# Computing the conformer gate projection directly in channel-major form, with a broadcast RMS scale, instead of turning row-major blocks

A Trainium2 kernel in raw Bass, reviewed for correctness before it was run.

## The reference

~~~python
import jax, jax.numpy as jnp
from jax import lax
import numpy as np
D_MODEL = 2048
BATCH = 1
SEQ = 256
DEPTH = 2
N_MIXERS = 2
N_HEADS = 16
HEAD_DIM = D_MODEL // N_HEADS
ATTN_WIDTH = N_HEADS * HEAD_DIM
MOBA_BLOCK = 256
MOBA_TOPK = 3
Q_CHUNK = 8
ROPE_THETA = 10000.0
CONV_WIDTH = D_MODEL
CONV_K = 31
RMS_EPS = 1e-6
LN_EPS = 1e-5
NEG = -1e30
N_ATTN_LAYERS = (DEPTH + 1) // 2
N_CONV_LAYERS = DEPTH // 2
kernel_name = "hybrid_moba_conformer_sandwich"
def rms_norm(x, g):
    xf = x.astype(jnp.float32)
    y = xf * lax.rsqrt(jnp.mean(xf * xf, axis=-1, keepdims=True) + RMS_EPS)
    return (y * g.astype(jnp.float32)).astype(x.dtype)
def layer_norm(x, g, b):
    xf = x.astype(jnp.float32)
    mu = jnp.mean(xf, axis=-1, keepdims=True)
    var = jnp.mean(jnp.square(xf - mu), axis=-1, keepdims=True)
    y = (xf - mu) * lax.rsqrt(var + LN_EPS)
    return (y * g.astype(jnp.float32) + b.astype(jnp.float32)).astype(x.dtype)
def apply_rope(t):
    s, d = t.shape[2], t.shape[3]
    half = d // 2
    inv_freq = 1.0 / (ROPE_THETA ** (jnp.arange(half, dtype=jnp.float32) * 2.0 / d))
    ang = jnp.arange(s, dtype=jnp.float32)[:, None] * inv_freq[None, :]
    cos, sin = jnp.cos(ang), jnp.sin(ang)
    tf = t.astype(jnp.float32)
    t1, t2 = tf[..., :half], tf[..., half:]
    return jnp.concatenate([t1 * cos - t2 * sin, t2 * cos + t1 * sin], axis=-1).astype(t.dtype)
def moba_attention(q, k, v):
    b, h, s, d = q.shape
    nb = -(-s // MOBA_BLOCK)
    pad = nb * MOBA_BLOCK - s
    kp = jnp.pad(k, ((0, 0), (0, 0), (0, pad), (0, 0)))
    vp = jnp.pad(v, ((0, 0), (0, 0), (0, pad), (0, 0)))
    k_blk = kp.reshape(b, h, nb, MOBA_BLOCK, d)
    v_blk = vp.reshape(b, h, nb, MOBA_BLOCK, d)
    k_mean = jnp.mean(k_blk.astype(jnp.float32), axis=3)
    scale = d ** -0.5
    q_blk = jnp.arange(s) // MOBA_BLOCK
    gate = jnp.einsum('bhsd,bhnd->bhsn', q.astype(jnp.float32), k_mean)
    past = jnp.arange(nb)[None, :] < q_blk[:, None]
    gate = jnp.where(past, gate, NEG)
    kk = min(MOBA_TOPK, nb)
    _, sel = lax.top_k(gate, kk)
    sel_valid = sel < q_blk[:, None]
    b_idx = jnp.arange(b)[:, None, None, None]
    h_idx = jnp.arange(h)[None, :, None, None]
    n_chunks = s // Q_CHUNK
    def chunk(c):
        start = c * Q_CHUNK
        qc = lax.dynamic_slice_in_dim(q, start, Q_CHUNK, axis=2)
        selc = lax.dynamic_slice_in_dim(sel, start, Q_CHUNK, axis=2)
        validc = lax.dynamic_slice_in_dim(sel_valid, start, Q_CHUNK, axis=2)
        j = start // MOBA_BLOCK
        k_own = lax.dynamic_index_in_dim(k_blk, j, axis=2, keepdims=False)
        v_own = lax.dynamic_index_in_dim(v_blk, j, axis=2, keepdims=False)
        k_sel = k_blk[b_idx, h_idx, selc]
        v_sel = v_blk[b_idx, h_idx, selc]
        s_own = jnp.einsum('bhqd,bhkd->bhqk', qc, k_own).astype(jnp.float32) * scale
        s_sel = jnp.einsum('bhqd,bhqnkd->bhqnk', qc, k_sel).astype(jnp.float32) * scale
        qpos = start + jnp.arange(Q_CHUNK)
        kpos = j * MOBA_BLOCK + jnp.arange(MOBA_BLOCK)
        s_own = jnp.where(kpos[None, :] <= qpos[:, None], s_own, NEG)
        s_sel = jnp.where(validc[..., None], s_sel, NEG)
        scores = jnp.concatenate(
            [s_own, s_sel.reshape(b, h, Q_CHUNK, kk * MOBA_BLOCK)], axis=-1)
        p = jax.nn.softmax(scores, axis=-1).astype(v.dtype)
        p_own = p[..., :MOBA_BLOCK]
        p_sel = p[..., MOBA_BLOCK:].reshape(b, h, Q_CHUNK, kk, MOBA_BLOCK)
        return (jnp.einsum('bhqk,bhkd->bhqd', p_own, v_own)
                + jnp.einsum('bhqnk,bhqnkd->bhqd', p_sel, v_sel))
    outs = lax.map(chunk, jnp.arange(n_chunks))
    return outs.transpose(1, 2, 0, 3, 4).reshape(b, h, s, d)
def moba_mixer(hn, w_in, w_out):
    b, s, _ = hn.shape
    proj = hn @ w_in
    q, k, v, z = jnp.split(proj, 4, axis=-1)
    to_heads = lambda t: t.reshape(b, s, N_HEADS, HEAD_DIM).transpose(0, 2, 1, 3)
    q, k, v = apply_rope(to_heads(q)), apply_rope(to_heads(k)), to_heads(v)
    o = moba_attention(q, k, v).transpose(0, 2, 1, 3).reshape(b, s, ATTN_WIDTH)
    return (o * jax.nn.silu(z)) @ w_out
def conformer_mixer(hn, w_in, b_in, w_dw, b_dw, ln_g, ln_b, w_out, b_out):
    proj = hn @ w_in
    ab = proj[..., :2 * CONV_WIDTH] + b_in
    z = proj[..., 2 * CONV_WIDTH:]
    a, g = jnp.split(ab, 2, axis=-1)
    u = a * jax.nn.sigmoid(g)
    u = lax.conv_general_dilated(
        u, w_dw[:, None, :].astype(u.dtype), window_strides=(1,),
        padding=((CONV_K - 1, 0),), dimension_numbers=('NWC', 'WIO', 'NWC'),
        feature_group_count=CONV_WIDTH) + b_dw
    u = jax.nn.silu(layer_norm(u, ln_g, ln_b))
    return (u * jax.nn.silu(z)) @ w_out + b_out
def setup_inputs(seed: int = 0) -> dict:
    key = jax.random.key(seed)
    ks = jax.random.split(key, 16)
    f32 = jnp.float32
    nrm = lambda k, shape, scale: jax.random.normal(k, shape, f32) * scale
    return {
        "x": nrm(ks[0], (BATCH, SEQ, D_MODEL), 1.0),
        "pre_norm_g": 1.0 + nrm(ks[1], (DEPTH, D_MODEL), 0.05),
        "post_norm_g": 1.0 + nrm(ks[2], (DEPTH, D_MODEL), 0.05),
        "attn_w_in": nrm(ks[3], (N_ATTN_LAYERS, D_MODEL, 4 * ATTN_WIDTH), D_MODEL ** -0.5),
        "attn_w_out": nrm(ks[4], (N_ATTN_LAYERS, ATTN_WIDTH, D_MODEL), ATTN_WIDTH ** -0.5),
        "conv_w_in": nrm(ks[5], (N_CONV_LAYERS, D_MODEL, 3 * CONV_WIDTH), D_MODEL ** -0.5),
        "conv_b_in": nrm(ks[6], (N_CONV_LAYERS, 2 * CONV_WIDTH), 0.02),
        "conv_w_dw": nrm(ks[7], (N_CONV_LAYERS, CONV_K, CONV_WIDTH), CONV_K ** -0.5),
        "conv_b_dw": nrm(ks[8], (N_CONV_LAYERS, CONV_WIDTH), 0.02),
        "conv_ln_g": 1.0 + nrm(ks[9], (N_CONV_LAYERS, CONV_WIDTH), 0.05),
        "conv_ln_b": nrm(ks[10], (N_CONV_LAYERS, CONV_WIDTH), 0.02),
        "conv_w_out": nrm(ks[11], (N_CONV_LAYERS, CONV_WIDTH, D_MODEL), CONV_WIDTH ** -0.5),
        "conv_b_out": nrm(ks[12], (N_CONV_LAYERS, D_MODEL), 0.02),
    }
def reference(x, pre_norm_g, post_norm_g, attn_w_in, attn_w_out, conv_w_in, conv_b_in,
              conv_w_dw, conv_b_dw, conv_ln_g, conv_ln_b, conv_w_out, conv_b_out):
    for i in range(DEPTH):
        hn = rms_norm(x, pre_norm_g[i])
        li = i // N_MIXERS
        if i % N_MIXERS == 0:
            y = moba_mixer(hn, attn_w_in[li], attn_w_out[li])
        else:
            y = conformer_mixer(hn, conv_w_in[li], conv_b_in[li], conv_w_dw[li], conv_b_dw[li],
                                conv_ln_g[li], conv_ln_b[li], conv_w_out[li], conv_b_out[li])
        x = x + rms_norm(y, post_norm_g[i])
    return x
_drawn_inputs = setup_inputs
def setup_inputs(seed=0):
    import zlib
    import numpy as np
    out = dict(_drawn_inputs(seed))
    spreads = {}
    factors = {'conv_b_in': 4.332, 'conv_ln_b': 4.847}
    for name, (base, spread) in spreads.items():
        noise = np.random.default_rng([zlib.crc32(name.encode()), seed]).standard_normal(out[name].shape)
        drawn = base * np.exp(spread * noise) if base else spread * noise
        out[name] = __import__('jax').numpy.asarray(drawn.astype(out[name].dtype))
    for name, factor in factors.items():
        out[name] = (out[name] * factor).astype(out[name].dtype)
    return out
~~~

## The kernel before

This version passed the check below.

Parts that the change does not touch are left out, as marked.

~~~python
import numpy as np
from contextlib import ExitStack
import concourse.bass as bass
from concourse import mybir
P = 128
SEQ = 256
D = 2048
MT = SEQ // P
KT = D // P
NCOL = 512
SL_K = 2
SLICES = KT // SL_K
RING = 4
LOADS = 4
G = 4
NG = D // NCOL
HALF = 64
TAPS = 31
PAD = TAPS - 1
UW = PAD + SEQ
SCALE = float(P) ** -0.5
RMS_EPS = 1e-6
LN_EPS = 1e-5
S_QKVZ = 0
S_OUT0 = S_QKVZ + 4 * NG * SLICES
S_AG = S_OUT0 + NG * SLICES
S_Z = S_AG + 2 * NG * SLICES
S_OUT1 = S_Z + NG * SLICES
V_PRE0, V_PRE1, V_BA, V_BG, V_BDW, V_LNG, V_LNB = range(0, 7 * KT, KT)
NPRE = 2 * KT
NVEC = 5 * KT
ROOT_AT = 27
STAT_AT = 25
ROWS_AT = (7, 9, 11, 23)
LEAD = 2
SPLIT_AFTER = ((), (), (2,), (3,), (4, 5), (6,), (7, 8), (9,))
FINE = 2
SQUARES_AFTER = (1, 2, 3, 5)
STAGED = 4
OUT_PARTS = ([slice(c, c + NCOL) for c in range(0, D, NCOL)],
             [slice(0, 768), slice(768, 1408), slice(1408, 1792), slice(1792, D)])
BLK = 32
BIASED_AT = {(0, 20): 1, (1, 14): 2, (2, 9): 3, (3, 5): 4, (4, 2): 5, (4, 26): 6, (5, 22): 7}
GLU_AT = {(0, 25): 1, (1, 19): 2, (2, 14): 3, (3, 10): 4, (4, 7): 5, (5, 1): 6, (5, 27): 7}
OUT1_ORDER = tuple([(n, k + i) for k in (0, 2, 4, 6) for n in (0, 1) for i in (0, 1)]
                   + [(n, i) for n in (2, 3) for i in range(SLICES)])
OUT1_LAST = (13, 15, 23, 31)
OUT1_POOL = 10
FINAL_AT = (0, 4, 8, 10)
SILU_AT = (1, 6)
OUT0_ORDER = tuple([(n, i) for n in (0, 1, 2) for i in range(6)] + [(n, i) for n in (0, 1, 2) for i in (6, 7)]
                   + [(3, i) for i in range(SLICES)])
OUT0_LAST = (19, 21, 23, 31)
OUT0_EVICT = (23, 25, 27)
TURN_Q, TURN_K = 15, 24
SCORES_AT = 26
TURN_P, VALUES_AT, GATE_ROWS_AT, TURN_U, SPLIT_U = 2, 4, 7, 8, 13
DW_ROWS = TAPS * KT // 4
def build(nc, x, pre_g, post_g, w_in0, w_out0, w_in1, b_in, w_dw, b_dw, ln_g, ln_b, w_out1, b_out,
          rope_cos, rope_sin, identity, causal, out):
    f32, f32r = mybir.dt.float32, mybir.dt.float32r
    ALU, ACT, AX = mybir.AluOpType, mybir.ActivationFunctionType, mybir.AxisListType
    ctx = ExitStack()
    with ctx:
        def sem(name):
            return ctx.enter_context(nc.semaphore(name))
        arena = ctx.enter_context(nc.sbuf_tensor("arena", [P, 207 * 256], f32))
        KB = 1024
# ... lines 69 to 78 left out
        w_hi = at("w_hi", 32 * KB, [P, RING, SL_K, NCOL], f32r)
        w_lo = at("w_lo", 48 * KB, [P, RING, SL_K, NCOL], f32r)
        xrow = at("xrow", 64 * KB, [P, MT, D])
        A = 80 * KB
        xT_hi = at("xT_hi", A, [P, KT, SEQ], f32r)
        xT_lo = at("xT_lo", A + 16 * KB, [P, KT, SEQ], f32r)
        gpost0 = at("gpost0", A, [P, D])
        B = 112 * KB
        uT_hi = at("uT_hi", B, [P, KT, SEQ], f32r)
        uT_lo = at("uT_lo", B + 16 * KB, [P, KT, SEQ], f32r)
        c_row = at("c_row", B, [P, MT, D])
        brow = at("brow", B + 16 * KB, [P, 2 * D])
        z_row1 = at("z_row1", B + 16 * KB, [P, MT, D])
        y1 = at("y1", B, [P, MT, D])
        zT = at("zT", B, [P, KT - G, SEQ])
        gpost1 = at("gpost1", A + 16 * KB, [P, D])
        bout = at("bout", A + 24 * KB, [P, D])
        Dr = 144 * KB
        q_row = at("q_row", Dr, [P, MT, NCOL])
        k_row = at("k_row", Dr + 4 * KB, [P, MT, NCOL])
        rope_t = at("rope_t", Dr + 8 * KB, [P, MT, NCOL])
        qT = at("qT", Dr + 12 * KB, [P, G, SEQ])
        kT = at("kT", Dr + 16 * KB, [P, G, SEQ])
        probs = at("probs", Dr + 20 * KB, [P, G, 3 * P])
        junk0 = at("junk0", Dr + 12 * KB, [P, NCOL])
        y0 = at("y0", Dr, [P, MT, D])
        ag_row = at("ag_row", Dr, [P, 2, MT, NCOL])
        sig = at("sig", Dr + 8 * KB, [P, 2, 2, SEQ])
        u_pad = at("u_pad", Dr + 12 * KB, [P, KT, UW])
        junk2 = at("junk2", B, [P, NCOL])
        yg1 = at("yg1", A, [P, MT, D])
        vT_hi = at("vT_hi", Dr, [P, KT, SEQ], f32r)
        vT_lo = at("vT_lo", Dr + 16 * KB, [P, KT, SEQ], f32r)
        C = 176 * KB
        v_row = at("v_row", C, [P, MT, NCOL])
        z_row = at("z_row", C + 4 * KB, [P, MT, NCOL])
        u_row = at("u_row", C + 8 * KB, [P, MT, NCOL])
        pT = at("pT", C + 12 * KB, [P, G, 3 * P])
        cT = at("cT", C, [P, KT, SEQ])
        uT = at("uT", C + 27 * KB, [P, G, SEQ])
        junk1 = at("junk1", C + 16 * KB, [P, NCOL])
        vec_rows = at("vec_rows", C, [NVEC, P])
        dw_rows = at("dw_rows", C + 512, [DW_ROWS, 4, P])
        pre_rows = at("pre_rows", C + 2 * KB + 512, [NPRE, P])
        vec = at("vec", C + 20 * KB, [P, NPRE + NVEC])
        taps = at("taps", C + 20 * KB + 512, [P, TAPS * KT])
        cos_t = at("cos_t", C + 22 * KB + 512, [P, MT, P])
        sin_t = at("sin_t", C + 23 * KB + 512, [P, MT, P])
        ident = at("ident", C + 24 * KB + 512, [P, P])
        mask = at("mask", C + 25 * KB, [P, P])
        small = at("small", C + 25 * KB + 512, [P, 128])
        idle = at("idle", C + 26 * KB + 512, [P, P], mybir.dt.bfloat16)
        ssq = small[:, 2:10].rearrange("p (m n) -> p m n", m=MT)
# ... lines 132 to 146 left out
        acc = ctx.enter_context(nc.psum_tensor("acc", [P, 2, MT, NCOL], f32))
        X = [ctx.enter_context(nc.psum_tensor(f"X{i}", [P, NCOL], f32)) for i in range(4)]
# ... lines 149 to 200 left out
        conv_step = sem("conv_step")
        conv_done = sem("conv_done")
        masked = sem("masked")
        cR_done = sem("cR_done")
        c_ready = sem("c_ready")
        bn_ready = sem("bn_ready")
        mv_ready = sem("mv_ready")
        var_ready = sem("var_ready")
        rstd_ready = sem("rstd_ready")
        stat_ready = sem("stat_ready")
        centred = sem("centred")
        norm_ready = sem("norm_ready")
        zT_done = sem("zT_done")
        z_turned = sem("z_turned")
        silu_ready = sem("silu_ready")
        t_ready = sem("t_ready")
        vhi_ready, vlo_ready = sem("vhi_ready"), sem("vlo_ready")
        y_ready = sem("y_ready")
        yg_ready = sem("yg_ready")
        o_ready = sem("o_ready")
        row0_done = sem("row0_done")
        part_ready = sem("part_ready")
        row1_done = sem("row1_done")
        stored = sem("stored")
        def conv_bank(e):
            return X[1 + e % 2]
# ... lines 227 to 229 left out
        def cols(w):
            return w.rearrange("(t p) n -> p t n", p=P)
        def rounds(first, it, per, s):
            in_loop = first == S_AG and not isinstance(it, int)
            shift = RING if in_loop or first + s >= S_AG + RING else 0
# ... lines 235 to 253 left out
        def _(sp):
            def load(first, it, per, j, w, col, k_group=None):
                u = first // 2 + j
                slot = u % LOADS
                if first or not isinstance(it, int) or it or j >= LOADS:
                    for i in (0, 1):
                        sp.wait_ge(lo_ready[(2 * u + i) % RING],
                                   rounds(first - 2 * LOADS, it, per, 2 * j + i))
                kg = j % 4 if k_group is None else k_group
# ... lines 263 to 269 left out
            def w_load(n, first, last, done):
                k = 2 * SL_K * n
                sp.dma_start(raw[:, n, first:last + 1], wv[:, k + first:k + last + 1, 0:NCOL]).then_inc(done, 16)
            sp.dma_start(ident[:], identity).then_inc(ident_in, 16)
            x_load(0, 0)
            w_load(0, 0, 0, tile_in[0])
# ... lines 276 to 301 left out
            for j in range(16):
                n, part = OUT0_ORDER[2 * j]
                load(S_OUT0, 0, 32, j, w_out0[0], n * NCOL, part // 2)
                if j == 3:
                    sp.wait_ge(w_used[RING - 1], rounds(S_OUT0, 0, 0, -1))
                    sp.dma_start(gpost0[:], post_g[0:1].to_broadcast([P, D])).then_inc(gpost0_in, 16)
            def pair_load(i, j):
                    u = S_AG // 2 + j
                    for r in (0, 1):
                        old = 2 * j + r - 2 * LOADS
                        if not isinstance(i, int):
                            sp.wait_ge(lo_ready[old % RING], rounds(S_AG, i, 16, old))
                        elif 0 <= old < RING:
                            sp.wait_ge(first_lo[old], 1)
                        else:
                            sp.wait_ge(lo_ready[old % RING], rounds(S_AG - 2 * LOADS, 0, 16, 2 * j + r))
                    kg = j % 4
                    for e in (0, 1):
# ... lines 320 to 323 left out
            for j in range(8):
                pair_load(0, j)
                if j == 6:
                    sp.wait_ge(w_used[RING - 1], rounds(S_OUT0, 0, 0, 4 * SLICES - 1))
                    sp.dma_start(brow[:], b_in[0:1].to_broadcast([P, 2 * D])).then_inc(bias_in, 16)
            with sp.Fori(1, NG) as i:
                for j in range(8):
# ... lines 331 to 334 left out
            for j in range(16):
                n, part = OUT1_ORDER[2 * j]
                load(S_OUT1, 0, 32, j, w_out1[0], n * NCOL, part // 2)
                if j == 5:
                    sp.wait_ge(w_used[RING - 1], rounds(S_OUT1, 0, 0, -1))
                    sp.dma_start(gpost1[:], post_g[1:2].to_broadcast([P, D])).then_inc(bcast1_in, 16)
                    sp.dma_start(bout[:], b_out[0:1].to_broadcast([P, D])).then_inc(bcast1_in, 16)
            ov = out.rearrange("b (m p) n -> p (b m) n", p=P)
            n = 0
# ... lines 344 to 350 left out
        def _(pe):
            def row_products(first, s, m, hi, lo):
# ... lines 353 to 360 left out
                return last
            def slice_products(first, it, per, s, hi, lo, place=None, banks=None):
                slot = s % RING
                block_no, part = place or (s // SLICES, s % SLICES)
                par = (first // SLICES + block_no) % 2
                pe.wait_ge(lo_ready[slot], rounds(first, it, per, s))
                order = [(i, m) for i in range(SL_K) for m in range(MT)]
                for n, (i, m) in enumerate(order):
                    k = SL_K * part + i
                    rows = slice(m * P, (m + 1) * P)
                    a = banks[m][:] if banks else acc[:, par, m]
                    nc.tensor.matmul(a, hi[:, k, rows], w_hi[:, slot, i], start=(k == 0), stop=False)
                    nc.tensor.matmul(a, hi[:, k, rows], w_lo[:, slot, i], start=False, stop=False)
                    last = nc.tensor.matmul(a, lo[:, k, rows], w_hi[:, slot, i], start=False,
                                            stop=(k == KT - 1))
                last.then_inc(w_used[slot], 1)
            def pair_T(rows, bank, tile):
                for i in range(2):
                    for m in range(MT):
                        last = nc.tensor.transpose(bank[:, i * SEQ + m * P:i * SEQ + (m + 1) * P],
                                                   rows[:, m, (tile + i) * P:(tile + i + 1) * P], ident[:])
                return last
            def row_T(h, m):
                pe.wait_ge(x1_ready[m], h + 1)
                for i in range(2):
                    last = nc.tensor.transpose(X[h % 4][:, i * SEQ + m * P:i * SEQ + (m + 1) * P],
                                               xrow[:, m, (2 * h + i) * P:(2 * h + i + 1) * P], ident[:])
                last.then_inc(xT_done, 1)
            def acc_free(b):
                o = b - 2
                if 0 <= o < 32:
                    pe.wait_ge(rows_out, o + 1)
                if 16 <= o < 20:
                    pe.wait_ge(acc_read, o - 15)
                if o >= 32:
                    pe.wait_ge(y_ready, MT * (o - 31))
            def input_T(layer, h):
# ... lines 398 to 413 left out
                else:
                    pair_T(xrow, X[h % 4], 2 * h).then_inc(xT_done, 1)
            def staged_products(h):
                slot = h % RING
# ... lines 418 to 421 left out
                for p, (xs, ws, needs) in enumerate(passes):
                    for which, count in needs:
                        pe.wait_ge(which, count)
                    for i in range(SL_K):
                        k = SL_K * h + i
                        for m in range(MT):
                            last = nc.tensor.matmul(acc[:, 0, m], xs[:, k, m * P:(m + 1) * P],
                                                    ws[:, slot, i], start=(k == 0 and p == 0), stop=False)
                last.then_inc(w_used[slot], 1)
            def tile_products(t):
                slot = t // 2
# ... lines 433 to 442 left out
                if t % 2:
                    last.then_inc(w_used[slot], 1)
            def first_block():
                tile_products(0)
# ... lines 447 to 529 left out
            for s in last_slices:
                pe.wait_ge(lo_ready[s % RING], rounds(S_OUT0, 0, 0, s))
                last = row_products(S_OUT0, s, 0, uT_hi, uT_lo)
            last.then_inc(row0_done, 1)
            for s in last_slices:
                if s == last_slices[-1]:
                    pe.wait_ge(ulo_ready, NG)
                    row_T(0, 0)
                    row_T(1, 0)
                row_products(S_OUT0, s, 1, uT_hi, uT_lo).then_inc(w_used[s % RING], 1)
            acc_free(20)
            def first_rows(h, m):
# ... lines 542 to 567 left out
            def conv_input_pair(h, buf, first):
                pe.wait_ge(glu_ready, h + 1)
                if not first:
                    pe.wait_ge(upad_ready, h)
                pair_T(ag_row[:, buf], X[0], 0).then_inc(agT_done, 1)
            def two_blocks(i, first):
                for s in range(SLICES if first else 0, 2 * SLICES):
                    if s % SLICES == 0:
                        if first:
                            acc_free(20 + s // SLICES)
                        else:
                            pe.wait_ge(rows_out, 20 + 2 * i + s // SLICES - 1)
                    slice_products(S_AG, i, 16, s, xT_hi, xT_lo)
                    if s == 3 and not first:
                        conv_input_pair(2 * i - 1, 1, False)
                    if s == (9 if first else 11):
                        conv_input_pair(2 * i, 0, first)
            two_blocks(0, True)
            with pe.Fori(1, NG) as i:
                two_blocks(i, False)
            def conv_rows(j):
                pe.wait_ge(conv_done, G * (j + 1))
                if j:
                    pe.wait_ge(c_ready, MT * j)
                else:
                    pe.wait_ge(upad_ready, 2 * NG)
                for m in range(MT):
                    for c in range(G):
                        last = nc.tensor.transpose(X[3 - 3 * m][:, c * P:(c + 1) * P],
                                                   cT[:, G * j + c, m * P:(m + 1) * P], ident[:])
                    last.then_inc(cR_done, 1)
            def statistics_wide():
                pe.wait_ge(rstd_ready, 1)
                for i, stat in enumerate((mv[:, :, 0], rstd)):
                    for m in range(MT):
                        last = nc.tensor.matmul(X[1][:, i * SEQ + m * P:i * SEQ + (m + 1) * P],
                                                stat[:, m:m + 1].to_broadcast([P, P]), ident[:],
                                                start=True, stop=True)
                last.then_inc(stat_ready, 1)
            def last_gate_T():
                pe.wait_ge(rows_out, 28 + NG)
                for b in range(2):
                    last = pair_T(z_row1, X[2 + b], G * (NG - 1) + 2 * b)
                last.then_inc(zT_done, 1)
            for s in range(4 * SLICES):
                if s % SLICES == 0:
                    acc_free(28 + s // SLICES)
                slice_products(S_Z, 0, 0, s, xT_hi, xT_lo)
                if s == 3:
                    conv_input_pair(2 * NG - 1, 1, False)
                if s in ROWS_AT:
                    conv_rows(ROWS_AT.index(s))
                if s == STAT_AT:
                    statistics_wide()
            for s in range(4 * SLICES):
                n, part = OUT1_ORDER[s]
                if part == 0:
                    acc_free(32 + n)
                if n == 0 and part % 2 == 0:
                    pe.wait_ge(vlo_ready, part // 2 + 1)
                if s < 4 * SLICES - RING:
                    slice_products(S_OUT1, 0, 0, s, vT_hi, vT_lo, (n, part))
                if s == 1:
                    last_gate_T()
            def last_products(m):
                for s in range(4 * SLICES - RING, 4 * SLICES):
                    slot = s % RING
                    pe.wait_ge(lo_ready[slot], rounds(S_OUT1, 0, 0, s))
                    for i in range(SL_K):
                        k = SL_K * (s % SLICES) + i
                        rows = slice(m * P, (m + 1) * P)
                        a = acc[:, 1, m]
                        nc.tensor.matmul(a, vT_hi[:, k, rows], w_hi[:, slot, i], start=False, stop=False)
                        nc.tensor.matmul(a, vT_hi[:, k, rows], w_lo[:, slot, i], start=False, stop=False)
                        last = nc.tensor.matmul(a, vT_lo[:, k, rows], w_hi[:, slot, i], start=False,
                                                stop=(k == KT - 1))
# ... lines 644 to 647 left out
        def _(act):
            def high(first, it, per, s):
# ... lines 650 to 660 left out
                if first or not isinstance(it, int) or it or s >= RING:
                    act.wait_ge(w_used[slot], rounds(first, it, per, s) - 1)
                nc.scalar.activation(w_hi[:, slot], raw[:, u % LOADS, 2 * half:2 * half + 2], ACT.Copy
                                     ).then_inc(hi_ready[slot], 1)
            def block_rows(first, it, per, s, dst, scale, func=ACT.Copy):
                act.wait_ge(w_used[RING - 1], rounds(first, it, per, s))
                par = ((first + s) // SLICES) % 2
                for m in range(MT):
                    last = nc.scalar.activation(dst[:, m], acc[:, par, m], func, scale=scale[:, m:m + 1])
                last.then_inc(rows_out, 1)
            def row_high(h, m):
                act.wait_ge(xT_done, units(h, m))
# ... lines 673 to 693 left out
            act.wait_ge(vec_T, 1)
            nc.scalar.activation(vec[:, 0:NPRE], X[3][:, 0:NPRE], ACT.Copy).then_inc(vec_ready, 1)
            act.wait_ge(vec_ready, 1)
            def input_squares(junk, n, m, before):
# ... lines 698 to 751 left out
            def group(g, first):
                for s in range(SLICES + LEAD if first else 0, 4 * SLICES):
# ... lines 754 to 760 left out
                    if s == 11:
                        if first:
                            act.wait_ge(rms_ready, 1)
                        block_rows(S_QKVZ, g, 32, 7, q_row, rms[0])
                    if s == 19:
# ... lines 766 to 777 left out
            def out0_squares(n):
                for m in range(MT):
                    if n == NG - 1 and m == 0:
                        act.wait_ge(row0_done, 1)
                    else:
                        act.wait_ge(w_used[OUT0_LAST[n] % RING], rounds(S_OUT0, 0, 0, OUT0_LAST[n]))
                    squares(junk1[:], out0_bank(n, m), m, n, 8 + MT * n + m)
                    if n == NG - 1 and m == 0:
# ... lines 786 to 825 left out
            def sigmoids(e):
                act.wait_ge(rows_out, 20 + e + 1)
                if e >= 2:
                    act.wait_ge(glu_ready, e - 1)
# ... lines 830 to 841 left out
                for c in range(2):
                    t = 2 * e + c
                    last = nc.scalar.activation(conv_bank(e)[:, c * SEQ:(c + 1) * SEQ], u_pad[:, t, 0:SEQ], ACT.Identity,
                                                scale=taps[:, t:t + 1], bias=vec[:, V_BDW + t:V_BDW + t + 1])
                last.then_inc(tap_ready, 1)
            for s in range(SLICES + LEAD, 2 * NG * SLICES):
                high(S_AG, 0, 16, s)
                e, at = (s - SLICES) // SLICES, s % SLICES
                if at == (3 if e == 0 else 4):
                    sigmoids(e)
                if at == (5 if e == 0 else 7):
                    first_taps(e)
            def affine_silu(n):
                act.wait_ge(norm_ready, n + 1)
                for t in range(4 * n, 4 * n + 4):
                    last = nc.scalar.activation(cT[:, t], cT[:, t], ACT.Silu, scale=vec[:, V_LNG + t:V_LNG + t + 1],
                                                bias=vec[:, V_LNB + t:V_LNB + t + 1])
                last.then_inc(silu_ready, 1)
            def final_high(n):
                act.wait_ge(t_ready, n + 1)
                nc.scalar.activation(vT_hi[:, 4 * n:4 * n + 4], cT[:, 4 * n:4 * n + 4], ACT.Copy).then_inc(vhi_ready, 1)
            for s in range(4 * SLICES):
                high(S_Z, 0, 0, s)
                if s == 4:
                    sigmoids(2 * NG - 1)
                if s == 7:
                    first_taps(2 * NG - 1)
                if s % SLICES == 3 and s > SLICES:
                    n = s // SLICES - 1
                    block_rows(S_Z, 0, 0, 8 * n + 7, z_row1[:, :, n * NCOL:(n + 1) * NCOL], rms[2], ACT.Silu)
                for j in range(NG - 1):
                    for m in range(MT):
                        if s == ROWS_AT[j] + 3:
                            act.wait_ge(cR_done, MT * j + m + 1)
                            nc.scalar.activation(c_row[:, m, j * NCOL:(j + 1) * NCOL], X[3 - 3 * m][:], ACT.Copy
                                                 ).then_inc(c_ready, 1)
                if s in (30, 31):
                    affine_silu(s - 30)
            def out1_squares(n):
                for m in range(MT):
                    act.wait_ge(y_ready, MT * n + m + 1)
                    squares(junk1[:], y1[:, m, n * NCOL:(n + 1) * NCOL], m, n, 24 + MT * n + m)
            for s in range(4 * SLICES):
                high(S_OUT1, 0, 0, s)
                if s == 3:
                    block_rows(S_Z, 0, 0, 31, z_row1[:, :, 3 * NCOL:4 * NCOL], rms[2], ACT.Silu)
                if s in FINAL_AT:
                    final_high(FINAL_AT.index(s))
                if s in SILU_AT:
                    affine_silu(2 + SILU_AT.index(s))
                if s in (18, 20, 28):
                    out1_squares((18, 20, 28).index(s))
            out1_squares(NG - 1)
        @block.vector
        def _(dve):
            def low(first, it, per, s):
                u = first // 2 + s // 2
                slot = s % RING
# ... lines 900 to 902 left out
                else:
                    dve.wait_ge(hi_ready[slot], rounds(first, it, per, s))
                nc.vector.tensor_tensor(lo_of(first, it, s), raw[:, u % LOADS, 2 * half:2 * half + 2],
                                        hi_of(first, it, s).bitcast(f32), ALU.subtract
                                        ).then_inc(first_lo[s] if apart(first, it, s) else lo_ready[slot], 1)
            def row_low(h, m):
                dve.wait_ge(xhi_ready, units(h, m))
# ... lines 910 to 925 left out
            def mean_square(first):
                nc.vector.tensor_scalar(mean_sq, first, 1.0 / D, RMS_EPS, ALU.mult, ALU.add).then_inc(ms_ready, 1)
            def mean_of_parts(ready, count):
                dve.wait_ge(ssq_ready, ready)
# ... lines 930 to 932 left out
            def tile_low(t):
# ... lines 934 to 947 left out
                nc.vector.tensor_tensor(w_lo[:, h, c], raw[:, 0, t], w_hi[:, h, c].bitcast(f32), ALU.subtract
                                        ).then_inc(lo_ready[h] if c else tile_wlo, 1)
            for h in range(SLICES):
                if h < FINE:
# ... lines 952 to 959 left out
            def gate_outputs(g):
                dve.wait_ge(pv_done, g + 1)
                dve.wait_ge(rows_out, 4 * (g + 1))
                dve.wait_ge(inv_ready, g + 1)
                if not (isinstance(g, int) and g == 0):
# ... lines 965 to 1088 left out
            def row_residual(m, hs):
                for h in hs:
                    c = slice(h * SEQ, (h + 1) * SEQ)
                    nc.vector.scalar_tensor_tensor(
                        out=xrow[:, m, c], in0=y0[:, m, c], scalar=rms[1][:, m:m + 1], in1=xrow[:, m, c],
                        op0=ALU.mult, op1=ALU.add).then_inc(x1_ready[m], 1)
            row_mean(0)
            out0_rows(NG - 1, (0,))
            dve.wait_ge(rms_ready, 2)
            row_residual(0, range(6))
            row_low(0, 0)
            row_low(1, 0)
            row_mean(1)
            out0_rows(NG - 1, (1,))
            dve.wait_ge(rms_ready, 3)
            row_residual(1, (0,))
            row_low(2, 0)
# ... lines 1106 to 1123 left out
            def rows_biased(e):
                dve.wait_ge(w_used[RING - 1], rounds(S_AG, 0, 16, SLICES * e + SLICES - 1))
                if e == 0:
                    dve.wait_ge(rms_ready, 4)
                    dve.wait_ge(bias_in, 16)
                if e >= 2:
                    dve.wait_ge(agT_done, e - 1)
                b = brow[:].rearrange("p (h c) -> p h c", h=2)[:, :, e * SEQ:(e + 1) * SEQ]
                for m in range(MT):
                    last = nc.vector.scalar_tensor_tensor(
                        out=ag_row[:, e % 2, m].rearrange("p (h c) -> p h c", h=2),
                        in0=acc[:, (S_AG // SLICES + e) % 2, m].rearrange("p (h c) -> p h c", h=2),
                        scalar=rms[2][:, m:m + 1], in1=b, op0=ALU.mult, op1=ALU.add)
                last.then_inc(rows_out, 1)
            def glu(e):
                dve.wait_ge(sig_ready, e + 1)
                a = ag_row[:, e % 2, :, 0:SEQ]
                nc.vector.tensor_tensor(a, a, sig[:, e % 2], ALU.mult).then_inc(glu_ready, 1)
            def conv_tap(h, c, k):
                part = conv_bank(h)[:, c * SEQ:(c + 1) * SEQ]
# ... lines 1144 to 1160 left out
                        rows_biased(BIASED_AT[h, k])
                    if (h, k) in GLU_AT:
                        glu(GLU_AT[h, k])
            def row_stats(n):
                for m in range(MT):
                    if n == NG - 1:
                        dve.wait_ge(cR_done, MT * n + m + 1)
                        rows = X[3 - 3 * m][:]
                    else:
                        dve.wait_ge(c_ready, MT * n + m + 1)
                        rows = c_row[:, m, n * NCOL:(n + 1) * NCOL]
                    nc.vector.bn_stats(bn[:, m, n], rows).then_inc(bn_ready, 1)
            def turn_gate(n, steps):
                if steps[0] == 0:
                    dve.wait_ge(rows_out, 28 + n + 1)
                for a in steps:
                    turn(zT[:, G * n:G * (n + 1)], z_row1[:, :, n * NCOL:(n + 1) * NCOL], a, z_turned)
            for n in range(NG - 1):
                row_stats(n)
            dve.wait_ge(bn_ready, MT * (NG - 1))
            turn_gate(0, (0, 1))
            row_stats(NG - 1)
            dve.wait_ge(bn_ready, MT * NG)
            for m in range(MT):
                nc.vector.bn_aggr(mv[:, m], bn[:, m]).then_inc(mv_ready, 1)
            dve.wait_ge(mv_ready, MT)
            nc.vector.tensor_scalar(var_eps, mv[:, :, 1], LN_EPS, None, ALU.add).then_inc(var_ready, 1)
            def normalise(n):
                wide = [X[1][:, i * SEQ:(i + 1) * SEQ].rearrange("p (o r) -> p o r", o=1).to_broadcast([P, 4, SEQ])
                        for i in range(2)]
                c = cT[:, 4 * n:4 * n + 4]
                dve.wait_ge(stat_ready, 1)
                nc.vector.tensor_tensor(c, c, wide[0], ALU.subtract).then_inc(centred, 1)
                dve.wait_ge(centred, n + 1)
                nc.vector.tensor_tensor(c, c, wide[1], ALU.mult).then_inc(norm_ready, 1)
            def gate(n):
                dve.wait_ge(silu_ready, n + 1)
                if n < NG - 1:
                    dve.wait_ge(z_turned, 4 * (n + 1))
                    c = cT[:, 4 * n:4 * n + 4]
                    last = nc.vector.tensor_tensor(c, c, zT[:, 4 * n:4 * n + 4], ALU.mult)
                else:
                    dve.wait_ge(zT_done, 1)
                    for b in range(2):
                        c = cT[:, 4 * n + 2 * b:4 * n + 2 * b + 2]
                        last = nc.vector.tensor_tensor(c, c, X[2 + b][:].rearrange("p (t r) -> p t r", t=2), ALU.mult)
                last.then_inc(t_ready, 1)
            def final_low(n):
                dve.wait_ge(vhi_ready, n + 1)
                nc.vector.tensor_tensor(vT_lo[:, 4 * n:4 * n + 4], cT[:, 4 * n:4 * n + 4],
                                        vT_hi[:, 4 * n:4 * n + 4].bitcast(f32), ALU.subtract).then_inc(vlo_ready, 1)
            turn_gate(0, (2, 3))
            turn_gate(1, (0,))
            normalise(0)
            normalise(1)
            turn_gate(1, (1,))
            gate(0)
            normalise(2)
            final_low(0)
            turn_gate(1, (2, 3))
            gate(1)
            normalise(3)
            final_low(1)
            turn_gate(2, range(4))
            gate(2)
            gate(3)
            final_low(2)
            final_low(3)
            def out1_biased(n, m):
                if n == NG - 1:
                    if m == 0:
                        dve.wait_ge(row0_done, 2)
                    else:
                        dve.wait_ge(row1_done, 1)
                else:
                    dve.wait_ge(w_used[OUT1_LAST[n] % RING], rounds(S_OUT1, 0, 0, OUT1_LAST[n]))
                if n == 0:
                    dve.wait_ge(bcast1_in, 32)
                c = slice(n * NCOL, (n + 1) * NCOL)
                nc.vector.tensor_tensor(y1[:, m, c], acc[:, n % 2, m], bout[:, c], ALU.add).then_inc(y_ready, 1)
            def out1_gained(n, m):
                dve.wait_ge(y_ready, MT * n + m + 1)
                c = slice(n * NCOL, (n + 1) * NCOL)
                nc.vector.tensor_tensor(yg1[:, m, c], y1[:, m, c], gpost1[:, c], ALU.mult).then_inc(yg_ready, 1)
            for s in range(OUT1_POOL, 4 * SLICES):
                low(S_OUT1, 0, 0, s)
# ... lines 1247 to 1255 left out
            def last_residual(m, c):
                nc.vector.scalar_tensor_tensor(
                    out=xrow[:, m, c], in0=yg1[:, m, c], scalar=rms[3][:, m:m + 1], in1=xrow[:, m, c],
                    op0=ALU.mult, op1=ALU.add).then_inc(o_ready, 1)
            def last_mean(ready, m):
                dve.wait_ge(ssq_ready, ready)
# ... lines 1262 to 1265 left out
            last_mean(31, 0)
            dve.wait_ge(rms_ready, 5)
            dve.wait_ge(yg_ready, MT * (NG - 1) + 1)
            for c in OUT_PARTS[0]:
# ... lines 1270 to 1272 left out
            last_mean(32, 1)
            dve.wait_ge(rms_ready, 6)
            dve.wait_ge(yg_ready, MT * NG)
            for c in OUT_PARTS[1]:
                last_residual(1, c)
        @block.gpsimd
        def _(pool):
# ... lines 1280 to 1286 left out
            pool.wait_ge(rope_in, 48)
            def rotate(row, block_no, steps):
                pool.wait_ge(rows_out, block_no)
                for m in range(MT):
                    v = row[:, m].rearrange("p (h d) -> p h d", h=G)
# ... lines 1292 to 1297 left out
                last.then_inc(rope_step, 1)
                pool.wait_ge(rope_step, steps + 1)
                for m in range(MT):
                    v = row[:, m].rearrange("p (h d) -> p h d", h=G)
                    last = nc.gpsimd.tensor_tensor(v, v, cos_t[:, m:m + 1, :].to_broadcast([P, G, P]), ALU.mult)
                last.then_inc(rope_step, 1)
                pool.wait_ge(rope_step, steps + 2)
                last = nc.gpsimd.tensor_tensor(row[:], row[:], rope_t[:], ALU.add)
                last.then_inc(rope_step, 1)
# ... lines 1307 to 1310 left out
            def low(first, it, per, s):
                u = first // 2 + s // 2
                slot = s % RING
                half = s % 2
                pool.wait_ge(hi_ready[slot], rounds(first, it, per, s))
                nc.gpsimd.tensor_tensor(w_lo[:, slot], raw[:, u % LOADS, 2 * half:2 * half + 2],
                                        w_hi[:, slot].bitcast(f32), ALU.subtract).then_inc(lo_ready[slot], 1)
            for m in range(MT):
                inverse_root(rms[1][:, m:m + 1], mean_sq[:, m:m + 1], m_half[:, m:m + 1], ms_ready, 2 + m, rms_ready)
# ... lines 1320 to 1335 left out
_ROPE_THETA = 10000.0
def kernel(x, pre_norm_g, post_norm_g, attn_w_in, attn_w_out, conv_w_in, conv_b_in, conv_w_dw, conv_b_dw,
# ... lines 1338 to 1352 left out
    for name, value in ins.items():
        a = np.ascontiguousarray(value)
        arrays[f"in_{name}"] = a
        args[name] = nc.dram_tensor(f"in_{name}", a.shape, mybir.dt.from_np(a.dtype), kind="ExternalInput").ap()
    args["out"] = nc.dram_tensor("out", (1, SEQ, D), mybir.dt.float32, kind="ExternalOutput").ap()
# ... lines 1358 to 1361 left out
~~~

## The change

The gate z of the conformer mixer is now produced already transposed: the weight slice becomes the stationary operand and the normalised input the moving one, so each PSUM half-bank holds 128 channels by 256 positions. This removes the Vector-engine block transposes and the last Tensor-engine transpose of z. The RMS factor now varies along the free axis, so a small identity matmul spreads it into `rms_wide` once. ScalarE evicts each block, VectorE multiplies by the scale, ScalarE applies Silu in place, and the gating multiply reads `zT` for all four groups.

~~~diff
--- before.py
+++ after.py
@@ -45,10 +45,13 @@
 OUT1_ORDER = tuple([(n, k + i) for k in (0, 2, 4, 6) for n in (0, 1) for i in (0, 1)]
                    + [(n, i) for n in (2, 3) for i in range(SLICES)])
 OUT1_LAST = (13, 15, 23, 31)
 OUT1_POOL = 10
-FINAL_AT = (0, 4, 8, 10)
+FINAL_AT = (0, 4, 8, 11)
 SILU_AT = (1, 6)
+GATE_SILU_AT = (28, 29, 29)
+LAST_GATE_AT = 9
+WIDE_AT = 12
 OUT0_ORDER = tuple([(n, i) for n in (0, 1, 2) for i in range(6)] + [(n, i) for n in (0, 1, 2) for i in (6, 7)]
                    + [(3, i) for i in range(SLICES)])
 OUT0_LAST = (19, 21, 23, 31)
 OUT0_EVICT = (23, 25, 27)
@@ -87,11 +90,10 @@
         uT_hi = at("uT_hi", B, [P, KT, SEQ], f32r)
         uT_lo = at("uT_lo", B + 16 * KB, [P, KT, SEQ], f32r)
         c_row = at("c_row", B, [P, MT, D])
         brow = at("brow", B + 16 * KB, [P, 2 * D])
-        z_row1 = at("z_row1", B + 16 * KB, [P, MT, D])
         y1 = at("y1", B, [P, MT, D])
-        zT = at("zT", B, [P, KT - G, SEQ])
+        zT = at("zT", B + 16 * KB, [P, KT, SEQ])
         gpost1 = at("gpost1", A + 16 * KB, [P, D])
         bout = at("bout", A + 24 * KB, [P, D])
         Dr = 144 * KB
         q_row = at("q_row", Dr, [P, MT, NCOL])
@@ -115,8 +117,9 @@
         u_row = at("u_row", C + 8 * KB, [P, MT, NCOL])
         pT = at("pT", C + 12 * KB, [P, G, 3 * P])
         cT = at("cT", C, [P, KT, SEQ])
         uT = at("uT", C + 27 * KB, [P, G, SEQ])
+        rms_wide = at("rms_wide", C + 27 * KB, [P, SEQ])
         junk1 = at("junk1", C + 16 * KB, [P, NCOL])
         vec_rows = at("vec_rows", C, [NVEC, P])
         dw_rows = at("dw_rows", C + 512, [DW_ROWS, 4, P])
         pre_rows = at("pre_rows", C + 2 * KB + 512, [NPRE, P])
@@ -209,10 +212,12 @@
         rstd_ready = sem("rstd_ready")
         stat_ready = sem("stat_ready")
         centred = sem("centred")
         norm_ready = sem("norm_ready")
-        zT_done = sem("zT_done")
-        z_turned = sem("z_turned")
+        wide_done = sem("wide_done")
+        wide_ready = sem("wide_ready")
+        z_scaled = sem("z_scaled")
+        z_ready = sem("z_ready")
         silu_ready = sem("silu_ready")
         t_ready = sem("t_ready")
         vhi_ready, vlo_ready = sem("vhi_ready"), sem("vlo_ready")
         y_ready = sem("y_ready")
@@ -373,8 +378,30 @@
                     nc.tensor.matmul(a, hi[:, k, rows], w_lo[:, slot, i], start=False, stop=False)
                     last = nc.tensor.matmul(a, lo[:, k, rows], w_hi[:, slot, i], start=False,
                                             stop=(k == KT - 1))
                 last.then_inc(w_used[slot], 1)
+            def column_products(first, s):
+                slot = s % RING
+                par = ((first + s) // SLICES) % 2
+                pe.wait_ge(lo_ready[slot], rounds(first, 0, 0, s))
+                for i in range(SL_K):
+                    k = SL_K * (s % SLICES) + i
+                    for c in range(G):
+                        a = acc[:, par, c // 2, (c % 2) * SEQ:(c % 2 + 1) * SEQ]
+                        cs = slice(c * P, (c + 1) * P)
+                        nc.tensor.matmul(a, w_hi[:, slot, i, cs], xT_hi[:, k], start=(k == 0 and c % 2 == 0), stop=False,
+                                         skip_group_check=True)
+                        nc.tensor.matmul(a, w_hi[:, slot, i, cs], xT_lo[:, k], start=False, stop=False,
+                                         skip_group_check=True)
+                        last = nc.tensor.matmul(a, w_lo[:, slot, i, cs], xT_hi[:, k], start=False, stop=(k == KT - 1),
+                                                skip_group_check=True)
+                last.then_inc(w_used[slot], 1)
+            def scale_wide():
+                pe.wait_ge(rms_ready, 4)
+                for m in range(MT):
+                    last = nc.tensor.matmul(X[3][:, m * P:(m + 1) * P], rms[2][:, m:m + 1].to_broadcast([P, P]), ident[:],
+                                            start=True, stop=True)
+                last.then_inc(wide_done, 1)
             def pair_T(rows, bank, tile):
                 for i in range(2):
                     for m in range(MT):
                         last = nc.tensor.transpose(bank[:, i * SEQ + m * P:i * SEQ + (m + 1) * P],
@@ -581,8 +608,10 @@
                     if s == 3 and not first:
                         conv_input_pair(2 * i - 1, 1, False)
                     if s == (9 if first else 11):
                         conv_input_pair(2 * i, 0, first)
+                    if s == WIDE_AT and first:
+                        scale_wide()
             two_blocks(0, True)
             with pe.Fori(1, NG) as i:
                 two_blocks(i, False)
             def conv_rows(j):
@@ -603,17 +632,12 @@
                         last = nc.tensor.matmul(X[1][:, i * SEQ + m * P:i * SEQ + (m + 1) * P],
                                                 stat[:, m:m + 1].to_broadcast([P, P]), ident[:],
                                                 start=True, stop=True)
                 last.then_inc(stat_ready, 1)
-            def last_gate_T():
-                pe.wait_ge(rows_out, 28 + NG)
-                for b in range(2):
-                    last = pair_T(z_row1, X[2 + b], G * (NG - 1) + 2 * b)
-                last.then_inc(zT_done, 1)
             for s in range(4 * SLICES):
                 if s % SLICES == 0:
                     acc_free(28 + s // SLICES)
-                slice_products(S_Z, 0, 0, s, xT_hi, xT_lo)
+                column_products(S_Z, s)
                 if s == 3:
                     conv_input_pair(2 * NG - 1, 1, False)
                 if s in ROWS_AT:
                     conv_rows(ROWS_AT.index(s))
@@ -626,10 +650,8 @@
                 if n == 0 and part % 2 == 0:
                     pe.wait_ge(vlo_ready, part // 2 + 1)
                 if s < 4 * SLICES - RING:
                     slice_products(S_OUT1, 0, 0, s, vT_hi, vT_lo, (n, part))
-                if s == 1:
-                    last_gate_T()
             def last_products(m):
                 for s in range(4 * SLICES - RING, 4 * SLICES):
                     slot = s % RING
                     pe.wait_ge(lo_ready[slot], rounds(S_OUT1, 0, 0, s))
@@ -850,8 +872,11 @@
                 if at == (3 if e == 0 else 4):
                     sigmoids(e)
                 if at == (5 if e == 0 else 7):
                     first_taps(e)
+                if s == WIDE_AT + 3:
+                    act.wait_ge(wide_done, 1)
+                    nc.scalar.activation(rms_wide[:], X[3][:, 0:SEQ], ACT.Copy).then_inc(wide_ready, 1)
             def affine_silu(n):
                 act.wait_ge(norm_ready, n + 1)
                 for t in range(4 * n, 4 * n + 4):
                     last = nc.scalar.activation(cT[:, t], cT[:, t], ACT.Silu, scale=vec[:, V_LNG + t:V_LNG + t + 1],
@@ -859,23 +884,37 @@
                 last.then_inc(silu_ready, 1)
             def final_high(n):
                 act.wait_ge(t_ready, n + 1)
                 nc.scalar.activation(vT_hi[:, 4 * n:4 * n + 4], cT[:, 4 * n:4 * n + 4], ACT.Copy).then_inc(vhi_ready, 1)
+            def gate_columns(n):
+                s = SLICES * n + SLICES - 1
+                act.wait_ge(w_used[RING - 1], rounds(S_Z, 0, 0, s))
+                par = ((S_Z + s) // SLICES) % 2
+                for m in range(MT):
+                    last = nc.scalar.activation(zT[:, 4 * n + 2 * m:4 * n + 2 * m + 2],
+                                                acc[:, par, m].rearrange("p (t r) -> p t r", t=2), ACT.Copy)
+                last.then_inc(rows_out, 1)
+            def gate_silu(n):
+                act.wait_ge(z_scaled, n + 1)
+                z = zT[:, 4 * n:4 * n + 4]
+                nc.scalar.activation(z, z, ACT.Silu).then_inc(z_ready, 1)
             for s in range(4 * SLICES):
                 high(S_Z, 0, 0, s)
                 if s == 4:
                     sigmoids(2 * NG - 1)
                 if s == 7:
                     first_taps(2 * NG - 1)
                 if s % SLICES == 3 and s > SLICES:
-                    n = s // SLICES - 1
-                    block_rows(S_Z, 0, 0, 8 * n + 7, z_row1[:, :, n * NCOL:(n + 1) * NCOL], rms[2], ACT.Silu)
+                    gate_columns(s // SLICES - 1)
                 for j in range(NG - 1):
                     for m in range(MT):
                         if s == ROWS_AT[j] + 3:
                             act.wait_ge(cR_done, MT * j + m + 1)
                             nc.scalar.activation(c_row[:, m, j * NCOL:(j + 1) * NCOL], X[3 - 3 * m][:], ACT.Copy
                                                  ).then_inc(c_ready, 1)
+                for n, at in enumerate(GATE_SILU_AT):
+                    if s == at:
+                        gate_silu(n)
                 if s in (30, 31):
                     affine_silu(s - 30)
             def out1_squares(n):
                 for m in range(MT):
@@ -883,9 +922,11 @@
                     squares(junk1[:], y1[:, m, n * NCOL:(n + 1) * NCOL], m, n, 24 + MT * n + m)
             for s in range(4 * SLICES):
                 high(S_OUT1, 0, 0, s)
                 if s == 3:
-                    block_rows(S_Z, 0, 0, 31, z_row1[:, :, 3 * NCOL:4 * NCOL], rms[2], ACT.Silu)
+                    gate_columns(NG - 1)
+                if s == LAST_GATE_AT:
+                    gate_silu(NG - 1)
                 if s in FINAL_AT:
                     final_high(FINAL_AT.index(s))
                 if s in SILU_AT:
                     affine_silu(2 + SILU_AT.index(s))
@@ -1169,17 +1210,19 @@
                     else:
                         dve.wait_ge(c_ready, MT * n + m + 1)
                         rows = c_row[:, m, n * NCOL:(n + 1) * NCOL]
                     nc.vector.bn_stats(bn[:, m, n], rows).then_inc(bn_ready, 1)
-            def turn_gate(n, steps):
-                if steps[0] == 0:
-                    dve.wait_ge(rows_out, 28 + n + 1)
-                for a in steps:
-                    turn(zT[:, G * n:G * (n + 1)], z_row1[:, :, n * NCOL:(n + 1) * NCOL], a, z_turned)
+            def scale_gate(n):
+                dve.wait_ge(rows_out, 28 + n + 1)
+                if n == 0:
+                    dve.wait_ge(wide_ready, 1)
+                z = zT[:, 4 * n:4 * n + 4]
+                nc.vector.tensor_tensor(z, z, rms_wide[:].rearrange("p (o r) -> p o r", o=1).to_broadcast([P, 4, SEQ]),
+                                        ALU.mult).then_inc(z_scaled, 1)
             for n in range(NG - 1):
                 row_stats(n)
             dve.wait_ge(bn_ready, MT * (NG - 1))
-            turn_gate(0, (0, 1))
+            scale_gate(0)
             row_stats(NG - 1)
             dve.wait_ge(bn_ready, MT * NG)
             for m in range(MT):
                 nc.vector.bn_aggr(mv[:, m], bn[:, m]).then_inc(mv_ready, 1)
@@ -1194,38 +1237,30 @@
                 dve.wait_ge(centred, n + 1)
                 nc.vector.tensor_tensor(c, c, wide[1], ALU.mult).then_inc(norm_ready, 1)
             def gate(n):
                 dve.wait_ge(silu_ready, n + 1)
-                if n < NG - 1:
-                    dve.wait_ge(z_turned, 4 * (n + 1))
-                    c = cT[:, 4 * n:4 * n + 4]
-                    last = nc.vector.tensor_tensor(c, c, zT[:, 4 * n:4 * n + 4], ALU.mult)
-                else:
-                    dve.wait_ge(zT_done, 1)
-                    for b in range(2):
-                        c = cT[:, 4 * n + 2 * b:4 * n + 2 * b + 2]
-                        last = nc.vector.tensor_tensor(c, c, X[2 + b][:].rearrange("p (t r) -> p t r", t=2), ALU.mult)
+                dve.wait_ge(z_ready, n + 1)
+                c = cT[:, 4 * n:4 * n + 4]
+                last = nc.vector.tensor_tensor(c, c, zT[:, 4 * n:4 * n + 4], ALU.mult)
                 last.then_inc(t_ready, 1)
             def final_low(n):
                 dve.wait_ge(vhi_ready, n + 1)
                 nc.vector.tensor_tensor(vT_lo[:, 4 * n:4 * n + 4], cT[:, 4 * n:4 * n + 4],
                                         vT_hi[:, 4 * n:4 * n + 4].bitcast(f32), ALU.subtract).then_inc(vlo_ready, 1)
-            turn_gate(0, (2, 3))
-            turn_gate(1, (0,))
+            scale_gate(1)
+            scale_gate(2)
             normalise(0)
             normalise(1)
-            turn_gate(1, (1,))
             gate(0)
             normalise(2)
             final_low(0)
-            turn_gate(1, (2, 3))
             gate(1)
             normalise(3)
             final_low(1)
-            turn_gate(2, range(4))
+            scale_gate(3)
             gate(2)
+            final_low(2)
             gate(3)
-            final_low(2)
             final_low(3)
             def out1_biased(n, m):
                 if n == NG - 1:
                     if m == 0:
~~~

## The check

The check is the build for the chip, then a run in the instruction-level simulator with its race detector on. The run must end, and the outputs must be finite and agree with the reference within bounds. The ways it can end:

A. it passes
B. a data race: two accesses to the same memory (SBUF, PSUM or DRAM) that nothing orders, a PSUM bank conflict among them
C. a semaphore race: a wait that different increments can meet, or an increment or clear that is not ordered with a wait and can change what the wait sees
D. deadlock or hang: instructions wait on each other for ever, whether the build finds the cycle, the simulator stops, or the run times out
E. NaN or inf turns up in an output or on the way
F. wrong values: finite, but they differ from the reference by more than the check allows
G. a read of memory that was never written or still holds another tile's data, or an access out of bounds
H. the build refuses the kernel: no space, an operand or instruction that the hardware rules do not allow, or a check of the builder such as low-precision accumulation
I. the chip stops the program with an error

## The review, before the run

**PSUM accumulation, the least trusted place.** `column_products` puts two groups in each bank: c=0,1 in `acc[:, par, 0]` and c=2,3 in `acc[:, par, 1]`.
- Only `start=(k == 0 and c % 2 == 0)` clears. At k=0 the even group clears the whole 2 KiB bank before the odd group's first write.
- The odd group has clear bits on its own 256 columns, so it overwrites and then accumulates. The Trainium skill's PSUM page names this idiom: first flag only once per bank, disjoint columns.
- No later start falls inside the block, and every matmul carries `skip_group_check=True`.

**Orientation.** `w_hi[:, slot, i, cs]` is [K,128] and `xT_hi[:, k]` is [K,256], so the output is channel by row.
- Chunk c lands at bank c//2, half c%2. `gate_columns` maps bank m to `zT[:, 4n+2m : 4n+2m+2]`, which is tile 4n+c and matches `cT`.
- All three hi/lo products are kept, and both operands stay f32r.

**RMS scale.** `scale_wide` yields X[3][i, m·128+j] = rms[2][j, m], the wanted row order. It repeats the form of `statistics_wide`.
- It waits `rms_ready` 4. PE has already passed `conv_input_pair(0)` at s=9, which needs `glu_ready` 1 and therefore `rows_biased(0)`, which waits the same value. No cycle arises.

**X[3].** Its earlier readers are the layer-1 input turns, which finish before the first AG block's products can end.
- ACT reads the bank at AG s=15.
- The next PE write is `conv_rows(0)` at Z s=7. PE gets there only through `lo_ready` of slices whose `high` follows that read in ACT's program. The conv banks are X[1], X[2]; turns use X[0].

**SBUF aliases.**
- `zT` occupies 128–144 KB, formerly `brow` and `z_row1`. The last `brow` read is `rows_biased(7)`. ACT waits `rows_out` 28 in `sigmoids(7)` at Z s=4, before its first `zT` write at s=11.
- `zT` no longer overlaps `c_row` or `y1`.
- `rms_wide` is at 203–204 KB over `uT`, dead once PE has waited `ulo_ready` NG. The arena ends at 207 KB.

**Counts.** `gate_columns` increments `rows_out` once per block (29 to 32), as `block_rows` did. `acc_free(28..33)` and `scale_gate(n)` at 29+n agree. `z_scaled`, `z_ready`, `wide_done` and `wide_ready` each have one producing engine.

**zT chain.** ACT copy, `rows_out`, DVE scale in place, `z_scaled`, ACT Silu in place, `z_ready`, DVE `gate`. Each handoff has a wait.

**Deadlock, Z phase.**
- `scale_gate(2)` needs ACT s=27, which needs Z slice 23 used. PE reaches that before `statistics_wide` at 25.
- ACT s=29 needs `z_scaled` 3, which DVE gives before any `normalise`, so it does not depend on `stat_ready`.
- `gate(0)` needs `affine_silu(0)` at s=30, with Z slice 26 used; `normalise(0)` is already done.

**Deadlock, OUT1 phase.**
- `final_high(1)` at s=4 needs slice 0 used, which needs `vlo_ready` 1 from `final_low(0)`, earlier in DVE order.
- `scale_gate(3)` needs `gate_columns(3)` at s=3.
- `gate(2)` needs `affine_silu(2)` at s=1. `final_high(2)` at s=8 needs slice 4 used, hence `vlo_ready` 2, which precedes it.
- `gate(3)` needs `gate_silu(3)` at s=9 and `affine_silu(3)` at s=6.
- `final_high(3)` at s=11 needs slice 7 used. Pool lows cover slices 0–9, so DVE's later lows are not needed yet. No cycle.

**Removed waits.** `last_gate_T` waited `rows_out` 32 at s=1; `acc_free(33)` waits the same value at s=2, before block 31's banks are reused. X[2] and X[3] have no further visible use.

**Numerics.** Silu(z·rms) is evaluated in fp32 as before; the scale is a separate multiply.

Chances: A 87%, B 4%, C 1%, D 3%, E 1%, F 2%, G 0.5%, H 1%, I 0.5%.

Forecast: A

## The result

The version passed the check. It also gave the right result on a Trainium2 chip.

## Why

**Two accumulation groups per bank.** Each `acc[:, par, m]` is one 2 KiB bank holding two 256-column channel chunks. The start flag is `start=(k == 0 and c % 2 == 0)`, so a bank is cleared once per block, by its even chunk and before the odd chunk's first write. The odd chunk finds its bits clear, overwrites, then adds.

With `start=(k == 0)` for every chunk, c=1 would clear the bits of c=0 after its three k=0 products. The k=1 product would then overwrite them, losing one of 16 contraction tiles. That variant was not run.

**The scale changes axis.** Rows now lie on the free axis, so a per-partition `scale=rms[2][:, m:m+1]` would scale by channel index. `scale_wide` uses `rms[2][:, m:m+1].to_broadcast([P, P])` against `ident`, giving every partition the row factors in row order. `scale_gate` broadcasts them over the four tiles before Silu, which is where the factor belongs.

**Layout.** Chunk c goes to bank c//2, half c%2. `zT[:, 4 * n + 2 * m:4 * n + 2 * m + 2]` reads it back as tile 4n+c, which is how `gate` pairs it with `cT`.

**Buffers.**
- `zT` takes the place of `z_row1`, where `brow` also lay. `rows_biased(7)` makes `rows_out` 28. ACT waits for 28 in `sigmoids(2 * NG - 1)` at s == 4, ahead of its first `zT` write at s == 11.
- `rms_wide` overlays `uT`. PE passed `pe.wait_ge(ulo_ready, NG)` before `scale_wide`, and ACT writes only after `wide_done`.
- `zT` passes between ACT and DVE through `rows_out`, `z_scaled` and `z_ready`, each raised by the last instruction that made the data.
- Bank reuse still rests on `rows_out`: `gate_columns` adds one per block, as `block_rows` did.

**Order in the last phase.** Here the margins are small.
- DVE's order is `final_low(1)`, `scale_gate(3)`, `gate(2)`, `final_low(2)`, `gate(3)`, `final_low(3)`. ACT runs `gate_columns(3)` at s=3, `final_high(1)` at 4, `final_high(2)` at 8, `gate_silu(3)` at 9 and `final_high(3)` at 11. These lists leave out the earlier steps and, on ACT, `affine_silu(3)` at s=6 and the `high` calls; each wait in one engine's full order points to something the other can already reach.
- `final_high(3)` must follow `gate_silu(3)` in ACT's order. At s=8 it would wait on `t_ready` 4, hence on `gate(3)`, hence on a `z_ready` that ACT raises only later. Not run.
- `OUT1_POOL = 10` sets an upper limit. ACT's `high` for slice 14 needs slice 10 used, and the low part of slice 10 comes from DVE after `final_low(3)`. With `final_high(3)` at s=14, ACT would be stopped at that `high`, ahead of the `vhi_ready` for which DVE's `final_low(3)` waits. Not run.
- The order matters less than it looks. With the old order (`gate(3)` before `final_low(2)`), `gate_silu(3)` at s=9 needs only slice 5, hence `vlo_ready` 2, so no cycle would form. At s=12, with `final_high(3)` moved behind it, it would: ACT's `high` there needs slice 8, hence `vlo_ready` 3, behind the waiting `gate(3)`. Not run.

**What is not settled.** No run with a part left out is shown, so none of these orderings is proved necessary. The release of X[3] by the readers of the layer-1 turns before `scale_wide` rests on lines left out. It is implied because any complete input product needs the values read from those banks. Whether `skip_group_check=True` was required is also not shown.

## On a chip

A simulator pass leaves open whether the chip's written-bits follow the same rule, since, by the Trainium skill's page "PSUM — Partial Sum Buffer", a group whose bits another group clears gives wrong numbers and no error there. Here the result line settles it for this version: it gave the right result on a Trainium2 chip. The timing margin of the new orderings on a chip is shown by nothing here.

## The review in hindsight

The forecast was right. The deciding step was the PSUM one: "At k=0 the even group clears the whole 2 KiB bank before the odd group's first write." It took the start flag, the chunk loop and the bank size together.

The deadlock walk was also sound. It placed `gate(3)` against `gate_silu(3)`, and `final_high(3)` against the slices whose low part Pool supplies.

One step was right but leaned on lines left out. "Its earlier readers are the layer-1 input turns, which finish before the first AG block's products can end" is stated as fact, though the waits that release X[3] are in lines left out. The conclusion follows from the data need of the products, a reason the review only hinted at.

The walk also stopped at "No cycle". It did not say that `final_high(3)` has room only up to s=13, which is what an engineer moving `FINAL_AT` needs.

## What to carry to other kernels

When two accumulation groups are open at once in the same PSUM bank and the same 32-partition quadrants, and the kernel does not instead memset the region to 0 and leave the start flag off every matmul, check that exactly one matmul, the first issued there, carries the start flag, that it writes every quadrant the other group writes, and that the groups use disjoint columns. When a product is turned from row-major to channel-major, check every per-row factor, because a per-partition scale no longer means a row. When work moves between in-order engines, list both engines' orders side by side and find the earliest and the latest trip each new wait can take, including the ring slot and the engine that prepares each slice.
